# A change to a kernel

A Trainium2 kernel in raw Bass. Each change is traced through the code before it is run; then its result is given, and at the end why.

## The inputs

From the reference program:

~~~python
D_MODEL = 1024
BATCH = 1
SEQ = 512
DEPTH = 2
DA_HEADS = 4
DA_HEAD_DIM = 64
DA_V_DIM = 2 * DA_HEAD_DIM
DA_QK = 2 * DA_HEADS * DA_HEAD_DIM
DA_WIDTH = DA_HEADS * DA_V_DIM
DIL_GROUPS = ((128, 1), (512, 4), (2048, 16))
DB_HEADS = 8
DB_HEAD_DIM = 64
DB_WIDTH = DB_HEADS * DB_HEAD_DIM
N_BRANCH = 2
FFN_HIDDEN = -(-8 * D_MODEL // (3 * 256)) * 256
ROPE_THETA = 10000.0
Q_BLOCK = 128
NORM_EPS = 1e-6
SUBLN_EPS = 1e-5
NEG_INF = -1e30
IN_SIZES = [DA_QK, DA_QK, DA_WIDTH] + [DB_WIDTH] * (3 * len(DIL_GROUPS)) + [N_BRANCH * D_MODEL]
IN_COLS = sum(IN_SIZES)
CHUNK = 64
EPS = 1e-6
NEG_INF_2 = -1e30
N_MIXERS = 4
GROUP_W = D_MODEL // N_MIXERS
D_MIX = N_MIXERS * GROUP_W
HEAD_DIM = 64
POOL_WINDOWS = (2, 4, 8, 16)
N_POOL_GROUPS = len(POOL_WINDOWS)
POOL_GROUP = GROUP_W // N_POOL_GROUPS
CA_HEADS = GROUP_W // HEAD_DIM
CA_LEFT_CHUNKS = 8
CA_MAX_REL = 256
CA_REL_SIZE = CHUNK + CA_MAX_REL
SA_HEADS = GROUP_W // HEAD_DIM
IDX_HEADS = 8
IDX_DIM = 64
MLA_HEADS = 4
def setup_inputs(seed=0):
    out = dict(first_inputs(seed))
    for name, value in second_inputs(seed + 1).items():
        if name != "x":
            out[name + "_2"] = value
    return out
def setup_inputs(seed=0):
    import zlib
    import numpy as np
    out = dict(_drawn_inputs(seed))
    spreads = {}
    factors = {'t5_table_2': 6.379,
     'b_mod_2': 3.206,
     'g_mix_2': 5.669,
     'pool_scale_2': 5.902,
     'ca_rel_2': 6.601,
     'mla_g_cq_2': 8.0,
     'mla_g_ckv_2': 8.0,
     'mla_w_uq_2': 3.475,
     'g_group_2': 5.748,
     'g_ffn_2': 5.739}
    for name, (base, spread) in spreads.items():
        noise = np.random.default_rng([zlib.crc32(name.encode()), seed]).standard_normal(out[name].shape)
        drawn = base * np.exp(spread * noise) if base else spread * noise
        out[name] = jnp.asarray(drawn.astype(out[name].dtype))
    for name, factor in factors.items():
        out[name] = (out[name] * factor).astype(out[name].dtype)
    return out
~~~

## The kernel

This version passes the check below. Parts that the changes do not touch are left out, as marked.

~~~python
import math
from contextlib import ExitStack
import numpy as np
import concourse.bass as bass
from concourse import mybir
F32 = mybir.dt.float32
F32R = mybir.dt.float32r
ACT = mybir.ActivationFunctionType
ALU = mybir.AluOpType
AX = mybir.AxisListType.X
P = 128
DEPTH = 2
SEQ = 512
DM = 1024
KT = DM // P
TT = SEQ // P
# ... lines 17 to 25 left out
CHUNK = 64
HEADS = 4
IDX_HEADS, IDX_DIM = 8, 64
TOPK = min(256, SEQ // 4)
REL = 320
SPAN = 2 * SEQ
PADW = 16
RING = 4
CUTS = 2
# ... lines 35 to 88 left out
        self.at, self.n = {}, 0
# ... lines 90 to 98 left out
    for at, name in enumerate(Z_ORDER[:Z_FRONT]):
# ... lines 100 to 148 left out
        self.loop, self.before = (i, K), self.n
# ... lines 150 to 153 left out
def shared(pool_sem, dve_sem, before=0):
# ... lines 155 to 160 left out
def counted(sem, before=0):
# ... lines 162 to 164 left out
def program(nc, t, out):
    ctx = ExitStack()
    with ctx:
        def sb(name, shape, where=ctx, dtype=F32):
            return where.enter_context(nc.sbuf_tensor(name, shape, dtype))
# ... lines 170 to 173 left out
        def sem(name):
            return ctx.enter_context(nc.semaphore(name))
# ... lines 176 to 178 left out
        w_cut = sems("w_cut", CUTS)
        next_in, next_cut = sems("next_in", CUTS + 1), sems("next_cut", 2)
# ... lines 181 to 222 left out
        const_in, rope_in, pro_pe, pro_ev, pro_sq, pro_row, pro_did, pro_sum, out_sem, scr = (sem(n) for n in (
            "const_in", "rope_in", "pro_pe", "pro_ev", "pro_sq", "pro_row", "pro_did", "pro_sum", "out_done", "scratch_done"))
        pro_root = sem("pro_root")
        pick_in, rows_out = sem("pick_in"), sem("rows_out")
        G, S, T = Ring(G_full, G_read), Ring(S_full, S_read), Ring(T_full, T_read)
        O = Ring(O_full, O_read)
        psG = ctx.enter_context(nc.psum_tensor("psG", [P, 2, 512], F32))
        psS = ctx.enter_context(nc.psum_tensor("psS", [P, 2, 1024], F32))
        psT = ctx.enter_context(nc.psum_tensor("psT", [P, 2, 512], F32))
        modv = sb("modv", [P, DEPTH, MODS])
        tick = sb("tick", [P, 4])
        ident, ones = sb("ident", [P, P]), sb("ones", [P, P])
# ... lines 235 to 239 left out
        xT = sb("xT", [P, KT, SEQ])
        at_h = region("h_words", 2 * KT * SEQ, ctx)
        hHi, hLo = at_h("hHi", 0, KT, SEQ, dtype=F32R), at_h("hLo", KT * SEQ, KT, SEQ, dtype=F32R)
        wring = sb("wring", [P, RING, KT, P])
        wHi, wLo = (sb(n, [P, CUTS, KT, P], dtype=F32R) for n in ("wHi", "wLo"))
        sq = sb("sq", [P, 2, SEQ])
# ... lines 246 to 258 left out
        e_rows = nc.dram_tensor("e_rows", (1 + DEPTH, HEADS, SPAN), F32, kind="Internal").ap()
# ... lines 260 to 267 left out
        def next_loads(sp, first, total=None, slots=range(RING)):
            for j in slots:
                if total is not None:
                    old = max(c for c in range(total) if c % RING == j)
                    sp.wait_ge(w_cut[old % CUTS], old // CUTS + 1)
                sp.dma_start(wring[:, j, :, :], t["w"][first + j]).then_inc(next_in[min(j, CUTS)], 16)
        def next_landed(sp):
            for s in next_in[:CUTS]:
                sp.wait_ge(s, 16)
            sp.wait_ge(next_in[CUTS], 16 * (RING - CUTS))
        def next_high(act, j):
            act.wait_ge(next_in[j], 16)
            act.activation(wHi[:, j, :, :], wring[:, j, :, :], ACT.Copy).then_inc(next_cut[0], 1)
        def next_rest(pool, slots):
            for n, j in enumerate(slots):
                pool.wait_ge(next_cut[0], n + 1)
                pool.tensor_tensor(wLo[:, j, :, :], wring[:, j, :, :], wHi[:, j, :, :], ALU.subtract).then_inc(next_cut[1], 1)
            pool.wait_ge(next_cut[1], CUTS)
        def load_chunk(sp, w, l, c, at=None):
            sp.dma_start(wring[:, c % RING, :, :], w[l, c if at is None else at]).then_inc(w_full[c % RING], 16)
        def next_chunks(sp, w, l, c, times, also=None):
# ... lines 289 to 295 left out
        def cut_high(act, c, i=None, Kc=0):
            until(act, w_full[c % RING], 16 * (c // RING + 1) if i is None else i * (16 * Kc // RING) + 16 * (c // RING + 1))
            act.activation(wHi[:, c % CUTS, :, :], wring[:, c % RING, :, :], ACT.Copy).then_inc(w_high, 1)
# ... lines 299 to 309 left out
        def cut_rest(pool, c, i=None):
            until(pool, w_high, c + 1 if i is None else i * RING + (c + 1))
            pool.tensor_tensor(wLo[:, c % CUTS, :, :], wring[:, c % RING, :, :], wHi[:, c % CUTS, :, :], ALU.subtract).then_inc(w_cut[c % CUTS], 1)
# ... lines 313 to 320 left out
        def gemm(pe, u, c, rhs, kts, i=None, Ku=0, Kc=0, start=True, stop=True, ready=None, used=True):
            pe.wait_ge(w_cut[c % CUTS], c // CUTS + 1 if i is None else i * (Kc // CUTS) + (c // CUTS + 1))
# ... lines 323 to 342 left out
        def rest_pool(pool, n0, src, hi, lo, n, ready, done):
            for j in range(n):
# ... lines 345 to 347 left out
                pool.tensor_tensor(lo(j), src(j), hi(j), ALU.subtract).then_inc(done, 1)
# ... lines 349 to 363 left out
        def norm_act_squares(act, st, tt, src, n, ready=None):
            for j in range(n):
# ... lines 366 to 373 left out
                act.activation(sq[:, st.n % 2, :], src(j), ACT.Square).then_inc(sq_full, 1)
                st.n += 1
            st.ends[st.n - 1] = tt
        def quarter_sums(pe, tt, parts, start=True, stop=True):
            for a in range(TT):
                for j, s in enumerate(parts):
                    mm = pe.matmul(psT[32 * a:32 * a + 32, T.slot(tt), 0:P], ones[:, 0:32], s[:, a * P:(a + 1) * P],
                                   start=start and j == 0, stop=stop and j == len(parts) - 1)
            return mm
        def keep_awake(pe, n, out=None):
            for _ in range(n):
                pe.matmul(psS[:, 0, 0:P] if out is None else out, ident[:, :], ident[:, :], start=True, stop=True)
        def norm_pe_sum(pe, tt, n):
            pe.wait_ge(acc_full, KT * n)
            pe.wait_ge(*T.is_free(tt))
            quarter_sums(pe, tt, (acc, squares[1])).then_inc(T.filled(tt), 1)
        def norm_pe_quarters(pe, tt, q0, n, awake=0):
            pe.wait_ge(*T.is_free(tt))
            for j in range(n):
                pe.wait_ge(sq_full, q0 + j + 1)
                mm = quarter_sums(pe, tt, (sq[:, (q0 + j) % 2, :],), j == 0, j == n - 1)
                mm.then_inc(sq_used if j < n - 1 else T.filled(tt), 1)
                if j < n - 2:
                    keep_awake(pe, awake)
        def norm_pe_spread(pe, tt, r):
            pe.wait_ge(inv_full, r + 1)
            for a in range(TT):
                mm = pe.matmul(psT[:, T.slot(tt), a * P:(a + 1) * P], spread[:, a, :], inv(tt), start=True, stop=True)
            mm.then_inc(rstd_full, 1)
        def norm_act_quarters(act, tt, width=DM):
            act.wait_ge(*T.is_full(tt))
            act.activation(root(tt), psT[:, T.slot(tt), 0:P], ACT.Sqrt, bias=eps[:, 0:1], scale=1.0 / width).then_inc(rms_full, 1)
# ... lines 406 to 408 left out
        def norm_dve_quarters(dve, tt, n, r, begun=False):
# ... lines 410 to 412 left out
            return psT[:, T.slot(tt), :]
        def norm_act_root(act, tt, width, e):
            act.wait_ge(*T.is_full(tt))
            act.activation(rms[:, :], psT[:, T.slot(tt), :], ACT.Sqrt, bias=eps[:, e:e + 1], scale=1.0 / width).then_inc(rms_full, 1)
# ... lines 417 to 422 left out
        at = region("words1", 2 * HID + 4096, blk)
# ... lines 424 to 440 left out
        vT, rot, sl = sq, tmp, tmp
# ... lines 442 to 456 left out
        d_GATE, d_VT, d_Q, d_K, d_OUT, d_V = range(GK_DA)
        g_DL = g_DA + (DA_HEADS - 1) * GK_DA + 3
        g_AB = g_DL + DL_PAIRS * GK_DL
        g_WO = g_AB + 2 * KT
        g_GU = g_WO + KT
        g_DN = g_GU + 2 * FT
        t_N1 = 0
        t_DA = 1
        t_DL = t_DA + TK_DA * DA_HEADS
        t_N2 = t_DL + TK_DL * DL_PAIRS
# ... lines 467 to 543 stand in the diff
                    for k in range(KT):
# ... lines 545 to 570 stand in the diff
                    w = weights_1
                    for s in w_full:
                        sp.sem_inc(s, 16)
                    sp.dma_start(mask[:, :, :], t["mask"]).then_inc(aux_in, 16)
                    sp.dma_start(bmod[:, :], t["v2"][l, :, V2_BMOD:V2_BMOD + MODS]).then_inc(aux_in, 16)
                    next_chunks(sp, w, l, RING, (CH1_GU - RING) // RING + 1)
                    sp.wait_ge(mg_full, 2 + KT)
                    sp.dma_start(cb[:, :], t["c"].unsqueeze(0).to_broadcast([P, DM])).then_inc(cb_in, 16)
                    for n in range(2):
                        sp.dma_start(modw[:, n, :], t["wmod"][l, n]).then_inc(mod_in[n], 16)
                    def mod_weights(i, j):
# ... lines 582 to 585 left out
                    for n in range(2 * FT + 2, MODS):
                        for _ in range(2):
                            sp.wait_ge(w_cut[c % CUTS], (c - RING) // CUTS + 1)
# ... lines 589 to 600 left out
                def _(pe):
# ... lines 602 to 606 left out
                    keep_awake(pe, 5)
                    for j in range(3):
                        gemm(pe, g_Q0 + j, CH1_DA + j, h, all_k, ready=None if j else h_done(0))
                    def attend(i, last):
# ... lines 611 to 617 left out
                        def scores(n):
# ... lines 619 to 622 left out
                            for c in range(2):
                                for k in (kHi, kLo):
                                    mm = pe.matmul(psS[:, S.slot(n), c * 512:(c + 1) * 512], qBoth[:, c, n * P:(n + 1) * P], k[:, c, :],
                                                   start=k is kHi, stop=k is kLo)
                            mm.then_inc(S.filled(n), 1)
                        def turn(n):
# ... lines 629 to 631 left out
                            for c in range(TT):
                                mm = pe.transpose(psT[:, T.slot(u), c * P:(c + 1) * P], Ad[:, n % 2, c * P:(c + 1) * P], ident[:, :])
# ... lines 634 to 641 left out
                        for c in range(TT):
                            mm = pe.transpose(psG[:, G.slot(v), c * P:(c + 1) * P], vT[:, 0, c * P:(c + 1) * P], ident[:, :])
# ... lines 644 to 650 left out
                        if last:
                            pe.wait_ge(*G.is_free(o, i, GK_DA))
                            keep_awake(pe, 10, psG[:, G.slot(o), 0:P])
                        turn(1)
                        if last:
                            keep_awake(pe, 9, psG[:, G.slot(o), 0:P])
# ... lines 657 to 786 left out
                def _(act):
                    st = Squares()
                    credits(act, T)
                    act.sem_inc(w_high, CUTS)
# ... lines 791 to 825 left out
                    def attend(i, last):
# ... lines 827 to 867 left out
                        act.activation(sq[:, 1, :], psG[:, G.slot(u), :], ACT.Square).then_inc(osq_full, 1)
# ... lines 869 to 885 left out
                    act.wait_ge(rows_out, 16)
                    def local(i, last):
                        for o, r, n in ((e_copies[l + 1], e_rows[l + 1], HEADS),
                                        (e_copies[0, bass.ds(l * half, half)], e_rows[0, bass.ds(l * half, half)], half)):
                            act.dma_start(o[:, bass.ds(i * (part * SPAN), part * SPAN)].rearrange("h (p m) -> h p m", p=part),
                                          r.unsqueeze(1).to_broadcast([n, part, SPAN])).then_inc(scr, 16)
# ... lines 892 to 927 left out
                        def out_T(n):
                            u = t_DL + 2 + 2 * n
                            for part, a, b in ((0, 0, SEQ), (1, SEQ, DL_KEYS)):
                                act.wait_ge(*T.is_full(u + part, i, TK_DL))
                                act.activation(PTl[:, n % 3, a:b], psT[:, T.slot(u + part), 0:b - a], ACT.Copy).then_inc(T.emptied(u + part), 1)
# ... lines 933 to 967 left out
                    norm_act_squares(act, st, t_N3, lambda j: xT[:, j, :], KT, lambda j: act.wait_ge(*shared(x_full, xd_full)(j)))
# ... lines 969 to 987 left out
                    norm_act_squares(act, st, t_X, tiles(xT), KT, lambda j: act.wait_ge(*shared(x_full, xd_full, 1)(j)))
                    norm_act_quarters(act, t_X)
                @block.gpsimd
                def _(pool):
                    def add_branch(buf, n0):
                        for j in range(KT):
# ... lines 994 to 996 left out
                            pool.tensor_tensor(xT[:, j, :], xT[:, j, :], buf[:, j, :], ALU.add).then_inc(x_full, 1)
# ... lines 998 to 1009 left out
                def _(dve):
# ... lines 1011 to 1016 left out
                    def normed(tt, r, gain, n, begun=False):
                        rstd = norm_dve_quarters(dve, tt, r, 2 * n, begun)
                        def rest(j):
                            dve.wait_ge(h_high, KT * n + j + 1)
                            dve.tensor_tensor(hLo[:, j, :], kept(whole)(j), hHi[:, j, :], ALU.subtract).then_inc(hd_full, 1)
                        for j in range(KT):
                            dve.scalar_tensor_tensor(kept(whole)(j), xT[:, j, :], vec[:, gain + j:gain + j + 1], rstd,
                                                     ALU.mult, ALU.mult).then_inc(tmp_full, 1)
# ... lines 1025 to 1065 left out
                    dve.wait_ge(rows_out, 16)
# ... lines 1067 to 1074 left out
                    def attend(i, last):
# ... lines 1076 to 1080 left out
                        def combine(n):
# ... lines 1082 to 1089 left out
                            dve.scalar_tensor_tensor(Ad[:, s, :], Pd[:, s, 1, :], stat[:, s, 6:7], Ad[:, s, :], ALU.mult, ALU.add).then_inc(a_full, 1)
# ... lines 1091 to 1114 left out
                        dve.scalar_tensor_tensor(oaT[:, i, :], oaT[:, i, :], sub_g, rstd[:, :], ALU.mult, ALU.mult).then_inc(o_full, 1)
# ... lines 1116 to 1121 left out
                    with dve.Fori(0, DL_PAIRS) as i:
# ... lines 1123 to 1129 left out
                        def largest(n):
# ... lines 1131 to 1136 left out
                            dve.tensor_scalar(stat[:, s, 1:2], stat[:, s, 0:1], -1.0, None, ALU.mult).then_inc(nb_full, 1)
                        def norm(n):
                            until(dve, p_full, i * UK + (4 * DA_HEADS + n + 1))
                            did(dve.reciprocal(stat[:, n % 2, 3:4], stat[:, n % 2, 2:3]))
                            dve.tensor_scalar(Pm[:, n % 3, :], Pm[:, n % 3, :], stat[:, n % 2, 3:4], None, ALU.mult).then_inc(a_full, 1)
# ... lines 1142 to 1147 left out
                    for j in range(DA_HEADS):
                        dve.wait_ge(o_high, j + 1)
                        dve.tensor_tensor(oaLo[:, j, :], oaT[:, j, :], oaHi[:, j, :], ALU.subtract).then_inc(o_rest, 1)
                    with dve.Fori(0, 2) as i:
                        did.enter(i, 8)
                        for j in range(4):
                            until(dve, sg_full, i * 4 + j + 1)
                            for b in range(2):
                                u = g_AB + 2 * j + b
                                until(dve, *G.is_full(u, i, 8))
                                dve.tensor_tensor(t2[:, b, :], psG[:, G.slot(u), :], sgs[:, j % 2, b, :], ALU.mult).then_inc(G.emptied(u), 1)
# ... lines 1159 to 1163 left out
                            dve.tensor_tensor(hLo[:, k, :], t2[:, 0, :], hHi[:, k, :], ALU.subtract).then_inc(mg_full, 1)
                            until(dve, mg_full, i * 4 + j + 3)
                        did.leave(2)
                    def branch(g0, tt, r, gain, n, buf):
                        add_none(dve, did)
                        with dve.Fori(0, 2) as i:
                            did.enter(i, 4)
                            for j in range(4):
# ... lines 1172 to 1176 left out
                                dve.tensor_tensor(squares[j % 2], buf[:, i * 4 + j, :], buf[:, i * 4 + j, :], ALU.mult).then_inc(acc_full, 1)
# ... lines 1178 to 1180 left out
                        for j in range(KT):
                            b = kept(buf)(j)
                            dve.scalar_tensor_tensor(b, buf[:, j, :], vec[:, gain + j:gain + j + 1], rstd, ALU.mult, ALU.mult).then_inc(tmp_full, 1)
                            if j in BY_DVE:
                                dve.wait_ge(tmp_full, KT * (2 * n + 1) + j + 1)
                                dve.tensor_tensor(xT[:, j, :], xT[:, j, :], b, ALU.add).then_inc(xd_full, 1)
# ... lines 1187 to 1191 left out
                    def modulate(j, i=None):
                        until(dve, mod_in[j % 2], 16 * (j // 2 + 1) if i is None else i * 32 + 16 * (j // 2 + 1))
                        did(dve.memset(tick[:, 2:3], 0.0))
                        dve.tensor_tensor_reduce(modw[:, j % 2, :], modw[:, j % 2, :], cb[:, :], 1.0, 0.0, ALU.mult, ALU.add,
                                                 small[:, 9 + j % 4:10 + j % 4]).then_inc(mod_used, 1)
                    dve.wait_ge(cb_full, 1)
                    with dve.Fori(0, FT // 2) as i:
                        did.enter(i, 7)
                        for j in range(2):
# ... lines 1201 to 1203 left out
                            dve.tensor_tensor(sl[:, j, :], sl[:, j, :], psG[:, G.slot(u), :], ALU.mult).then_inc(G.emptied(u), 1)
# ... lines 1205 to 1207 left out
                            dve.tensor_tensor(hidLo[:, k, :], sl[:, j, :], hidHi[:, k, :], ALU.subtract).then_inc(hid_full, 1)
# ... lines 1209 to 1223 left out
        at = region("words2", 28064, blk)
# ... lines 1225 to 1230 left out
        Vca, Vsa, Vml = at("Vca", 10752, TT, HEADS, 65), at("Vsa", 11808, TT, 65), at("Vml", 22656, TT, HEADS, 65)
# ... lines 1232 to 1235 left out
        T_tab = at("T_tab", 15904, HEADS, SEQ)
# ... lines 1237 to 1249 left out
        rec, var, rs = sb("rec", [P, 2, HEADS], blk), sb("var", [P, 16], blk), sb("rs", [P, 16], blk)
        half, r_col = sb("half", [P, 1], blk), sb("r_col", [P, TT], blk)
        vT = sq
# ... lines 1253 to 1256 left out
        m_qn, m_qr, m_qrot, m_kn, m_v, m_pool = 0, 512, 768, 1024, 1280, 1536
        g, tr, o = mixing_uses()
        done = list(DONE_AT.values())
        z_pos = {name: n for n, name in enumerate(Z_ORDER)}
        g_GU2 = g.n
        g_DN2 = g_GU2 + 2 * FT
        t_N1, t_N2, t_X = tr["N1"], tr["N2"], tr["X"]
        q_CQ, q_CK, q_N2 = 0, 2, 3
        s_KR, s_IDX = 0, 2
        NI = IDX_HEADS * (TT - 1)
        s_ATT = s_IDX + NI
# ... lines 1268 to 1274 stand in the diff
                    w = weights_2
                    def chunk(c):
                        sp.wait_ge(w_cut[c % CUTS], (c - RING) // CUTS + 1)
                        load_chunk(sp, w, l, c)
                    for s in w_full:
                        sp.sem_inc(s, 16)
                    for dst, src in ((kr_pick[:, :, :], t["kr_pick"]), (c16[:, :], t["rope16c"]), (s16[:, :], t["rope16s"]),
                                     (mw[:, :], t["mw"][l]), (pool_scale[:, :], t["pool_scale"][l]), (inv_n[:, :, :], t["inv_n"]),
                                     (gfin[:, :], t["g_final"])):
                        sp.dma_start(dst, src).then_inc(aux_in, 16)
                    for c in range(RING, 2 * RING):
                        chunk(c)
                    sp.wait_ge(scr, 32 * DEPTH * DL_PAIRS)
# ... lines 1288 to 1298 left out
                    next_loads(sp, l * CH2 + (DEPTH * CH1 + CH2), CH2, (1, 2, 3, 0))
# ... lines 1300 to 1302 left out
                def _(pe):
# ... lines 1304 to 1308 left out
                    keep_awake(pe, 5)
# ... lines 1310 to 1316 left out
                    def turn_values(name):
# ... lines 1318 to 1320 left out
                        for c in range(TT):
                            mm = pe.transpose(psT[:, T.slot(u), c * P:(c + 1) * P], vT[:, n % 2, c * P:(c + 1) * P], ident[:, :])
                        mm.then_inc(T.filled(u), 1)
                    def index_scores(n):
# ... lines 1325 to 1332 left out
                        for b in range(2):
                            u = s_IDX + 2 * n + b
                            pe.matmul(psS[:, S.slot(u), 0:nk], iq[64 * b:64 * b + 64, hp, qt * P:(qt + 1) * P],
                                      ik[64 * b:64 * b + 64, 0:nk], start=True, stop=True).then_inc(S.filled(u), 1)
                    for at, name in enumerate(Z_ORDER[:Z_FRONT]):
# ... lines 1338 to 1344 left out
                        if at == 3:
                            turn_values("v6")
                            pe.wait_ge(aux_in, 112)
                            for b in range(2):
                                pe.wait_ge(*S.is_free(s_KR + b))
                                pe.matmul(psS[:, S.slot(s_KR + b), 0:512], kr_pick[:, b, :], vT[:, 0, :], start=True, stop=True)\
                                  .then_inc(S.filled(s_KR + b), 1)
                    turn_values("v15")
                    def scores(p):
# ... lines 1354 to 1369 left out
                        for b in range(2):
                            u = s_ATT + 2 * p + b
                            mm = pe.matmul(psS[:, S.slot(u), 0:nk], q[64 * b:64 * b + 64, :], k[64 * b:64 * b + 64, :],
# ... lines 1373 to 1375 left out
                        if kind == "ml":
                            for b in range(2):
                                u, r = s_ATT + 2 * p + b, 64 * b + 32 * hp
                                pe.matmul(psS[:, S.slot(u), 0:nk], qr[r:r + 32, cols], kr[r:r + 32, 0:nk], start=False, stop=True)\
# ... lines 1380 to 1513 left out
                def _(act):
# ... lines 1515 to 1528 left out
                    act.sem_inc(w_high, CUTS)
# ... lines 1530 to 1565 left out
                    def index_relu(n):
# ... lines 1567 to 1570 left out
                        act.activation(relu[:, n % 4, 0:nk], psS[:, S.slot(s_IDX + n), 0:nk], ACT.Relu).then_inc(S.emptied(s_IDX + n), 1)
# ... lines 1572 to 1583 left out
                    def out_T(p):
                        nk = P * (pair(p)[1] + 1)
                        for n in (2 * p, 2 * p + 1):
                            act.wait_ge(*T.is_full(tr[n]))
                            act.activation(PT[:, n % 4, 0:nk], psT[:, T.slot(tr[n]), 0:nk], ACT.Copy).then_inc(T.emptied(tr[n]), 1)
# ... lines 1589 to 1610 left out
                    for s in range(STEPS + 1):
# ... lines 1612 to 1640 left out
                        if s in (5, 6):
                            j, name = s - 5, ("CQ", "CK")[s - 5]
                            act.wait_ge(*T.is_full(tr[name]))
                            act.activation(c_sum[:, j, :], psT[:, T.slot(tr[name]), 0:P], ACT.Copy).then_inc(T.emptied(tr[name]), 1)
# ... lines 1645 to 1673 left out
                def _(pool):
# ... lines 1675 to 1704 left out
                    pool.tensor_tensor(mw[:, m_pool:m_pool + 2 * P], mw[:, m_pool:m_pool + 2 * P], pool_scale[:, :], ALU.mult).then_inc(scale_full, 1)
                    for c in range(CUTS, Z_FRONT + CUTS):
                        cut_rest(pool, c)
                    def combine(n):
                        _, qt, hp = pair(n // 2)
# ... lines 1710 to 1714 left out
                    sums = window_sums()
                    for s in range(STEPS + 1):
                        if s - 1 in TILE_AT:
                            c = CH2_Z + z_pos[TILE_AT[s - 1]] + CUTS
                            cut_rest(pool, c)
                            pool.wait_ge(w_cut[c % CUTS], c // CUTS + 1)
# ... lines 1721 to 1725 left out
                        if s == 9:
                            pool.wait_ge(tab_in, 16)
                            pool.memset(T_tab[0:CHUNK, :, SEQ - CHUNK:SEQ], FAR).then_inc(t5_full, 1)
# ... lines 1729 to 1743 left out
                def _(dve):
# ... lines 1745 to 1753 left out
                    def scaled(tt, r, n, col):
                        rstd = norm_dve_quarters(dve, tt, r, n, begun=not n)
                        def rest(j):
                            dve.wait_ge(h_high, KT * n + j + 1)
                            dve.scalar_tensor_tensor(hLo[:, j, :], kept(whole)(j), modc[:, col + j:col + j + 1], hHi[:, j, :],
                                                     ALU.add, ALU.subtract).then_inc(hd_full, 1)
                        for j in range(KT):
                            dve.scalar_tensor_tensor(kept(whole)(j), xT[:, j, :], gains[:, n, j:j + 1], rstd, ALU.mult, ALU.mult).then_inc(z_full, 1)
# ... lines 1762 to 1779 left out
                    def take(r):
# ... lines 1781 to 1784 left out
                        if r % ROUNDS == ROUNDS - 1:
                            dve.tensor_scalar(s, s, FILL, FAR, ALU.not_equal, ALU.mult).then_inc(pen_full, 1)
                    dve.wait_ge(aux_in, 112)
                    for b, table in enumerate((c16, s16)):
                        dve.wait_ge(*S.is_full(s_KR + b))
                        dve.tensor_tensor(tmp[:, b, :], psS[:, S.slot(s_KR + b), 0:512], table[:, :], ALU.mult).then_inc(S.emptied(s_KR + b), 1)
# ... lines 1791 to 1814 left out
                    def add_out(name, j):
                        u = g[name]
                        dve.wait_ge(*G.is_full(u))
                        dve.scalar_tensor_tensor(xT[:, j, :], psG[:, G.slot(u), :], modc[:, 2 * KT + j:2 * KT + j + 1], xT[:, j, :],
                                                 ALU.mult, ALU.add).then_inc(G.emptied(u), 1)
# ... lines 1820 to 1834 left out
                    def mix(name):
# ... lines 1836 to 1840 left out
                        else:
                            s = psO(u)[:, 0:65 * HEADS].rearrange("p (h d) -> p h d", h=HEADS)
                            did(dve.reciprocal(rec[:, n % 2, :].unsqueeze(2), s[:, :, 64:65]))
                            dve.tensor_tensor(y.rearrange("p (h d) -> p h d", h=HEADS), s[:, :, 0:64],
                                              rec[:, n % 2, :].unsqueeze(2).to_broadcast([P, HEADS, 64]), ALU.mult).then_inc(O.emptied(u), 1)
# ... lines 1846 to 1853 left out
                    for s in range(STEPS + 1):
# ... lines 1855 to 1858 left out
                        if s == 8:
                            dve.wait_ge(*T.is_full(tr["SQ"]))
                            for j in range(2):
                                dve.scalar_tensor_tensor(cq[:, j, :], cq[:, j, :], vec2[:, V2_GCQ + j:V2_GCQ + j + 1], psT[:, T.slot(tr["SQ"]), :],
                                                         ALU.mult, ALU.mult).then_inc(z2_full, 1)
# ... lines 1864 to 1866 left out
                            dve.scalar_tensor_tensor(ckv[:, :], ckv[:, :], vec2[:, V2_GCKV:V2_GCKV + 1], psT[:, T.slot(tr["SK"]), :],
                                                     ALU.mult, ALU.mult).then_inc(z2_full, 1)
# ... lines 1869 to 1872 left out
                            for j, (name, table) in enumerate((("qr", c16), ("qrot", s16))):
                                u = g[name]
                                dve.wait_ge(*G.is_full(u))
                                dve.scalar_tensor_tensor(sq[:, j, :], psG[:, G.slot(u), :], -(96 ** -0.5), table[:, :],
                                                         ALU.mult, ALU.mult).then_inc(G.emptied(u), 1)
                            for name in ("qr", "qrot"):
                                dve.wait_ge(*G.is_read(g[name]))
                            dve.tensor_tensor(qr[:, :], sq[:, 0, :], sq[:, 1, :], ALU.add).then_inc(z2_full, 1)
# ... lines 1881 to 1895 left out
                    def add_branch(g0, col, n):
                        add_none(dve, did)
                        with dve.Fori(0, 2) as i:
                            did.enter(i, 4)
                            for j in range(4):
                                add_square(dve, did, j)
                                until(dve, *G.is_full(g0 + j, i, 4))
                                xk = xT[:, i * 4 + j, :]
                                dve.scalar_tensor_tensor(xk, psG[:, G.slot(g0 + j), :], modc[:, bass.ds(i * 4 + (col + j), 1)], xk,
                                                         ALU.mult, ALU.add).then_inc(G.emptied(g0 + j), 1)
                                until(dve, *G.is_read(g0 + j, i, 4))
                                dve.tensor_tensor(squares[j % 2], xk, xk, ALU.mult).then_inc(acc_full, 1)
# ... lines 1908 to 1910 left out
                    with dve.Fori(0, FT // 2) as i:
                        did.enter(i, 2)
                        for j in range(2):
# ... lines 1914 to 1916 left out
                            dve.tensor_tensor(tmp[:, j, :], tmp[:, j, :], psG[:, G.slot(u), :], ALU.mult).then_inc(G.emptied(u), 1)
# ... lines 1918 to 1920 left out
                            dve.tensor_tensor(hidLo[:, k, :], tmp[:, j, :], hidHi[:, k, :], ALU.subtract).then_inc(hid_full, 1)
# ... lines 1922 to 1925 left out
        with nc.Block() as block:
            rows = [psS[:, 0, :], psS[:, 1, :], psG[:, :, :].rearrange("p a b -> p (a b)"), psT[:, :, :].rearrange("p a b -> p (a b)")]
            @block.scalar
            def _(act):
                for k in range(0, KT, 2):
                    act.activation(x_out[:, k, :], xT[:, k, :], ACT.Copy, scale=gfin[:, k:k + 1]).then_inc(h_high, 1)
                for a in (0, 2):
                    act.wait_ge(o_full, a + 1)
                    act.wait_ge(rs_full, 1)
                    act.activation(o_sb[:, a, :], rows[a], ACT.Copy, scale=r_col[:, a:a + 1]).then_inc(o_high, 1)
            @block.tensor
            def _(pe):
                pe.transpose(psT[:, 1, 0:P], inv(0), ident[:, :]).then_inc(rstd_full, 1)
                for k in range(KT):
                    pe.wait_ge((h_high, h_full)[k % 2], k // 2 + 1)
                    for a in range(TT - 1):
                        mm = pe.transpose(rows[a][:, k * P:(k + 1) * P], x_out[:, k, a * P:(a + 1) * P], ident[:, :])
# ... lines 1943 to 1945 left out
                for k in range(KT):
                    mm = pe.transpose(rows[TT - 1][:, k * P:(k + 1) * P], x_out[:, k, (TT - 1) * P:TT * P], ident[:, :])
                mm.then_inc(o_full, 1)
            @block.vector
            def _(dve):
                def scaled_tile(k):
                    dve.tensor_scalar(x_out[:, k, :], xT[:, k, :], gfin[:, k:k + 1], None, ALU.mult).then_inc(h_full, 1)
# ... lines 1953 to 1957 left out
                dve.tensor_copy(r_col[:, :], psT[:, 1, 0:P].rearrange("p (a b) -> p a b", a=TT)[:, :, 0]).then_inc(rs_full, 1)
                dve.wait_ge(rs_full, 1)
                for a in (1, 3):
                    dve.wait_ge(o_full, a + 1)
                    dve.tensor_scalar(o_sb[:, a, :], rows[a], r_col[:, a:a + 1], None, ALU.mult).then_inc(o_rest, 1)
            @block.sync
            def _(sp):
# ... lines 1965 to 1969 left out
def constants():
    f = np.float32
    pos = np.arange(SEQ, dtype=f)
    p = np.arange(P)
    inv = (1.0 / (10000.0 ** (np.arange(0, 64, 2, dtype=np.float64) / 64))).astype(f)
    ang = pos[None, :] * inv[p % 32][:, None]
    c, s = np.cos(ang), np.where(p[:, None] % 64 < 32, -np.sin(ang), np.sin(ang))
    inv16 = (10000.0 ** (-np.arange(16) / 16.0)).astype(f)
    ang = pos[None, :] * inv16[p % 16][:, None]
    c16, s16 = np.cos(ang), np.where(p[:, None] % 32 < 16, -np.sin(ang), np.sin(ang))
    i, r, j = p[:, None, None], np.arange(DL)[None, :, None], np.arange(SEQ)[None, None, :]
    near = np.abs(DL * i + r - j) <= BAND
    k = np.arange(P)[None, None, :]
# ... lines 1983 to 1995 stand in the diff
    kr_pick = (p[:, None, None] == src[None, :, :]).astype(f)
    return {
        "ident": np.eye(P, dtype=f),
# ... lines 1999 to 2008 stand in the diff
def columns(v):
    return v.reshape(-1, P).T
def layout(a):
    f = np.float32
    t = constants()
    t["x"] = a["x"][0]
    w = np.zeros((DEPTH * (CH1 + CH2) + RING, P, KT, P), f)
    w1, w2 = w[:DEPTH * CH1].reshape(DEPTH, CH1, P, KT, P), w[DEPTH * CH1:-RING].reshape(DEPTH, CH2, P, KT, P)
    v1 = np.zeros((DEPTH + 1, P, V1), f)
    for l in range(DEPTH):
# ... lines 2019 to 2049 left out
        for at, name in ((V1_MIXPRE, "norm_mix_pre"), (V1_MIXPOST, "norm_mix_post"), (V1_FFNPRE, "norm_ffn_pre"),
                         (V1_FFNPOST, "norm_ffn_post"), (V1_SUBLN, "subln_g")):
            c = columns(a[name][l])
            v1[l, :, at:at + c.shape[1]] = c
        v1[l, :, V1_LINIT] = 0.8 - 0.6 * math.exp(-0.3 * l)
        v1[l, :, V1_LINIT + 1] = 1.0 - (0.8 - 0.6 * math.exp(-0.3 * l))
        v1[l, :, V1_LAM:] = a["lam"][l].reshape(1, -1)
    t["w"], t["v1"] = w, v1
    v2 = np.zeros((DEPTH + 1, P, V2), f)
    mw = np.zeros((DEPTH, P, MW), f)
    half = (np.arange(32) + 16) % 32
    for l in range(DEPTH):
        wi = a["w_in_2"][l]
        blank = np.zeros((DM, 24), f)
# ... lines 2064 to 2066 left out
        r = np.arange
# ... lines 2068 to 2084 left out
        for at, v in ((V2_BMOD, a["b_mod_2"]), (V2_GMIX, a["g_mix_2"]), (V2_POOL, a["pool_scale_2"]),
                      (V2_GCQ, a["mla_g_cq_2"]), (V2_GCKV, a["mla_g_ckv_2"]), (V2_GGRP, a["g_group_2"]),
                      (V2_GFFN, a["g_ffn_2"])):
# ... lines 2088 to 2090 left out
        both = np.zeros((2, P, P), f)
        for g in range(4):
            at = 64 * (g % 2)
            both[g // 2, at:at + 64, at:at + 64] = a["pool_w_2"][l, g]
        by_k = lambda w: w.reshape(2, P, -1).transpose(1, 0, 2).reshape(P, -1)
        mw[l] = np.concatenate([
            by_k(uq[:, :, 0:64].reshape(256, 256)), by_k(uq[:, ROPE_ROWS, 64:96].reshape(256, P)),
            by_k(uq[:, ROPE_ROWS][:, :, 64 + half].reshape(256, P)), ukv[:, :, 0:64].reshape(P, 256), ukv[:, :, 64:128].reshape(P, 256),
            both.transpose(1, 0, 2).reshape(P, 2 * P)], axis=1)
    t["v2"], t["mw"] = v2, mw
    t["pool_scale"] = np.broadcast_to(a["pool_scale_2"][:, None, :], (DEPTH, P, 2 * P))
# ... lines 2102 to 2111 stand in the diff
    from concourse.bass_utils import run_bass_kernel_spmd
    arrays = layout({k: np.asarray(v) for k, v in inputs.items()})
    nc = bacc.Bacc("TRN2", target_bir_lowering=False, num_devices=1)
    t = {k: nc.dram_tensor(f"in_{k}", v.shape, F32, kind="ExternalInput").ap() for k, v in arrays.items()}
    out = nc.dram_tensor("out", (SEQ, DM), F32, kind="ExternalOutput").ap()
    program(nc, t, out)
    r = run_bass_kernel_spmd(nc, [{f"in_{k}": v for k, v in arrays.items()}], core_ids=[0])
    return r.results[0]["out"].reshape(1, SEQ, DM)
~~~

## The check

Each version is built for the chip and then run in the instruction-level simulator with its race detector on. The run must end, and the outputs must be finite and agree with the reference within bounds. A version can fail by a data race, a semaphore race, a deadlock, NaN or inf, wrong values, a read of memory that it has not written, or a refusal by the build. The simulator fills memory that was never written with NaN and refuses most reads of bytes that still belong to an earlier tile.

## Change 1, to the kernel above

~~~diff
--- before.py
+++ after.py
@@ -467,77 +467,66 @@
         t_N3, t_N4, t_X = t_N2 + 1, t_N2 + 2, t_N2 + 3
         s_DL = DA_HEADS * 4
         xin_sb = at("xin_sb", 0, TT, DM)
-        t5, t5_pick = at("t5", 4096, HEADS), at("t5_pick", 4104, SPAN)
-        ca_rel, ca_flip = at("ca_rel", 5128, DEPTH, 3, HEADS), at("ca_flip", 5152, 3, REL)
-        e_sb = at("e_sb", 8224, 1 + DEPTH, SPAN)
-        REL_AT = SEQ - 1 - (REL - CHUNK)
-        ROWS = 2 + DEPTH
+        e_in, e_sb = at("e_in", 8192, P), at("e_sb", 8192 + P, P)
+        E_ROWS = (1 + DEPTH) * HEADS * SPAN // P
         banks = [psT[:, 0, :], psT[:, 1, :], psG[:, 0, :], psG[:, 1, :]] + [psS[:, n // 2, 512 * (n % 2):512 * (n % 2) + 512] for n in range(4)]
         with nc.Block() as block:
             @block.sync
             def _(sp):
-                sp.dma_start(ident[:, :], t["ident"]).then_inc(const_in, 16)
                 for a in range(TT):
                     sp.dma_start(xin_sb[:, a, :], t["x"][a * P:(a + 1) * P, :]).then_inc(xin[a], 16)
                 next_loads(sp, 0, slots=range(CUTS))
-                sp.dma_start(t5[0:32, :], t["t5"]).then_inc(pick_in, 16)
-                sp.dma_start(t5_pick[0:32, :], t["t5_pick"]).then_inc(pick_in, 16)
-                sp.dma_start(ca_rel[:, :, :, :], t["ca_rel"].rearrange("l p k h -> p l k h")).then_inc(pick_in, 16)
-                sp.dma_start(ca_flip[:, :, :], t["ca_flip"]).then_inc(pick_in, 16)
+                sp.dma_start(e_in[0:E_ROWS, :], t["e"]).then_inc(pick_in, 16)
                 sp.dma_start(ropec[:, :], t["ropec"]).then_inc(rope_in, 16)
                 sp.dma_start(ropes[:, :], t["ropes"]).then_inc(rope_in, 16)
                 sp.dma_start(vec[:, :], t["v1"][0]).then_inc(rope_in, 16)
                 sp.dma_start(vec2[:, :], t["v2"][0]).then_inc(rope_in, 16)
                 next_loads(sp, 0, slots=range(CUTS, RING))
+                sp.wait_ge(pro_row, 1)
+                sp.dma_start(e_rows.rearrange("n h (a b) -> (n h a) b", b=P), e_sb[0:E_ROWS, :]).then_inc(rows_out, 16)
                 sp.wait_ge(rope_in, 64)
                 next_landed(sp)
-                sp.wait_ge(pro_ev, KT + ROWS)
-                sp.dma_start(e_rows.rearrange("n h m -> h n m"), e_sb[0:HEADS, :, :]).then_inc(rows_out, 16)
             @block.vector
             def _(dve):
                 did = Chain(dve, pro_did)
+                did(dve.memset(ones[:, :], 1.0))
                 dve.memset(eps[:, 0:1], NORM_EPS)
                 dve.memset(eps[:, 1:2], SUBLN_EPS)
                 dve.memset(tick[:, :], 0.0)
-                did(dve.memset(ones[:, :], 1.0))
                 did(dve.memset(spread[:, :, :], 0.0))
                 for a in range(TT):
                     did(dve.memset(spread[32 * a:32 * a + 1, a, :], 1.0))
                 for k in range(KT):
                     dve.wait_ge(pro_pe, k + 1)
                     dve.tensor_copy(xT[:, k, :], banks[k]).then_inc(pro_ev, 1)
-                for n in range(2):
-                    dve.wait_ge(pro_row, n + 1)
-                    dve.tensor_scalar(e_sb[0:HEADS, 0, 512 * n:512 * n + 512], psS[0:HEADS, 0, 512 * n:512 * n + 512], -1.0, None, ALU.mult).then_inc(pro_ev, 1)
+                dve.wait_ge(pick_in, 16)
+                dve.tensor_scalar(e_sb[0:E_ROWS, :], e_in[0:E_ROWS, :], -1.0, None, ALU.mult).then_inc(pro_row, 1)
                 dve.wait_ge(pro_root, 1)
                 dve.reciprocal(inv(0), root(0))
-                end = REL_AT + REL
-                for n in range(DEPTH):
-                    e = e_sb[0:HEADS, 1 + n, :]
-                    dve.wait_ge(pro_row, n + 3)
-                    did(dve.tensor_scalar(e[:, REL_AT:end], psS[0:HEADS, 1, 512 * n:512 * n + REL], -1.0, None, ALU.mult))
-                    did(dve.tensor_copy(e[:, 0:REL_AT], e[:, REL_AT:REL_AT + 1].to_broadcast([HEADS, REL_AT])))
-                    dve.tensor_copy(e[:, end:SPAN], e[:, end - 1:end].to_broadcast([HEADS, SPAN - end])).then_inc(pro_ev, 1)
             @block.scalar
             def _(act):
+                act.dma_start(ident[:, :], t["ident"]).then_inc(const_in, 16)
                 act.preload_act_table(ACT.Sqrt)
                 for k in range(KT):
-                    act.wait_ge(pro_ev, k + 1)
+                    act.wait_ge(pro_pe, k + 1)
                     if k >= 2:
                         act.wait_ge(pro_sum, k - 1)
-                    act.activation(sq[:, k % 2, :], xT[:, k, :], ACT.Square).then_inc(pro_sq, 1)
-                    if k in (KT - 4, KT - 2):
-                        next_high(act, (k - (KT - 4)) // 2)
+                    act.activation(sq[:, k % 2, :], banks[k], ACT.Square).then_inc(pro_sq, 1)
                 act.wait_ge(pro_sum, KT)
                 act.activation(root(0), psT[:, 0, 0:P], ACT.Sqrt, bias=eps[:, 0:1], scale=1.0 / DM).then_inc(pro_root, 1)
             @block.gpsimd
             def _(pool):
-                next_rest(pool, (0, 1))
+                for j in range(CUTS):
+                    pool.wait_ge(next_in[j], 16)
+                    pool.tensor_copy(wHi[:, j, :, :], wring[:, j, :, :]).then_inc(next_cut[0], 1)
+                    pool.wait_ge(next_cut[0], j + 1)
+                    pool.tensor_tensor(wLo[:, j, :, :], wring[:, j, :, :], wHi[:, j, :, :], ALU.subtract).then_inc(next_cut[1], 1)
+                pool.wait_ge(next_cut[1], CUTS)
             @block.tensor
             def _(pe):
-                def sums(k):
-                    pe.wait_ge(pro_sq, k + 1)
-                    quarter_sums(pe, 0, (sq[:, k % 2, :],), k == 0, k == KT - 1).then_inc(pro_sum, 1)
+                pe.wait_ge(pro_did, 1)
+                for _ in range(9):
+                    pe.matmul(banks[KT - 1][:, 0:P], ones[:, :], ones[:, :], start=True, stop=True)
                 pe.wait_ge(const_in, 16)
                 for a in range(TT):
                     pe.wait_ge(xin[a], 16)
@@ -545,26 +534,16 @@
                         mm = pe.transpose(banks[k][:, a * P:(a + 1) * P], xin_sb[:, a, k * P:(k + 1) * P], ident[:, :])
                         if a == TT - 1:
                             mm.then_inc(pro_pe, 1)
-                pe.wait_ge(pro_did, 2 + TT)
-                for k in range(KT - 2):
-                    sums(k)
-                pe.wait_ge(pro_ev, KT)
-                pe.wait_ge(pick_in, 64)
-                for n in range(2):
-                    pe.matmul(psS[0:HEADS, 0, 512 * n:512 * n + 512], t5[0:32, :], t5_pick[0:32, 512 * n:512 * n + 512],
-                              start=True, stop=True).then_inc(pro_row, 1)
-                sums(KT - 2)
-                sums(KT - 1)
-                for n in range(DEPTH):
-                    for j in range(3):
-                        rows = min(P, REL - j * P)
-                        at = REL - j * P - rows
-                        mm = pe.matmul(psS[0:HEADS, 1, 512 * n + at:512 * n + at + rows], ca_rel[0:rows, n, j, :],
-                                       ca_flip[0:rows, j, at:at + rows], start=True, stop=True)
-                    mm.then_inc(pro_row, 1)
-                pe.wait_ge(pro_sum, KT)
+                for k in range(KT):
+                    pe.wait_ge(pro_sq, k + 1)
+                    if k < 2:
+                        pe.wait_ge(pro_ev, k + 1)
+                    mm = quarter_sums(pe, 0, (sq[:, k % 2, :],), k == 0, k == KT - 1)
+                    mm.then_inc(pro_sum, 1)
+                    if 2 <= k < KT - 1:
+                        keep_awake(pe, 1, psT[:, 1, 0:P])
         nc.all_engine_barrier(sems_to_clear=layer_sems)
-        with nc.Fori(0, DEPTH) as l:
+        for l in range(DEPTH):
             with nc.Block() as block:
                 @block.sync
                 def _(sp):
@@ -1268,7 +1247,7 @@
         first_sparse = PAIRS // 3 * 4 + 4
         def psO(u):
             return psS[:, O.slot(u), 512:1024]
-        with nc.Fori(0, DEPTH) as l:
+        for l in range(DEPTH):
             with nc.Block() as block:
                 @block.sync
                 def _(sp):
@@ -1983,13 +1962,6 @@
     mid = np.broadcast_to(np.abs(i - k) <= BAND, (P, DL, P))
     far = np.broadcast_to((i - k) % 4 == 0, (P, DL, P))
     mask = np.where(np.concatenate([near, mid, far], axis=2), f(0), f(NEG))
-    rel = np.arange(SPAN) - (SEQ - 1)
-    n = np.abs(rel)
-    large = 8 + (np.log(np.maximum(n, 1).astype(f) / f(8)) / f(math.log(16)) * f(8)).astype(np.int32)
-    bucket = np.where(rel > 0, 16, 0) + np.where(n < 8, n, np.minimum(large, 15))
-    t5_pick = (np.arange(32)[:, None] == bucket[None, :]).astype(f)
-    ca_flip = np.zeros((3 * P, REL), f)
-    ca_flip[:REL] = np.eye(REL)[::-1]
     wins = np.array([2, 4, 8, 16])[(p[:, None] // 64 + 2 * np.arange(2)[None, :])]
     inv_n = f(1) / np.minimum(np.arange(SEQ)[None, None, :] + 1, wins[:, :, None]).astype(f)
     src = np.stack([p % 32, (p + 16) % 32]) + 96
@@ -1999,10 +1971,16 @@
         "mask": mask.astype(f),
         "ropec": c.astype(f), "ropes": s.astype(f),
         "rope16c": c16.astype(f), "rope16s": s16.astype(f),
-        "t5_pick": t5_pick, "ca_flip": np.ascontiguousarray(ca_flip.reshape(3, P, REL).transpose(1, 0, 2)),
         "inv_n": inv_n.astype(f),
         "kr_pick": kr_pick,
     }
+def buckets():
+    f = np.float32
+    rel = np.arange(SPAN) - (SEQ - 1)
+    n = np.abs(rel)
+    large = 8 + (np.log(np.maximum(n, 1).astype(f) / f(8)) / f(math.log(16)) * f(8)).astype(np.int32)
+    bucket = np.where(rel > 0, 16, 0) + np.where(n < 8, n, np.minimum(large, 15))
+    return bucket
 def column_tile(w, cols):
     part = w[:, cols] if not isinstance(cols, int) else w[:, cols:cols + P]
     return part.reshape(-1, P, P).transpose(1, 0, 2)
@@ -2102,10 +2080,9 @@
     t["wmod"] = a["w_mod_2"].transpose(0, 2, 1).reshape(DEPTH, MODS, P, DM)
     t["c"] = a["c_2"][0]
     t["g_final"] = columns(a["g_final_2"])
-    t["t5"] = a["t5_table_2"]
-    rel = np.zeros((DEPTH, 3 * P, HEADS), f)
-    rel[:, :REL] = a["ca_rel_2"].transpose(0, 2, 1)
-    t["ca_rel"] = rel.reshape(DEPTH, 3, P, HEADS).transpose(0, 2, 1, 3)
+    at = SEQ - 1 - (REL - CHUNK)
+    rows = [a["t5_table_2"][buckets()].T] + [np.pad(r[:, ::-1], ((0, 0), (at, SPAN - at - REL)), mode="edge") for r in a["ca_rel_2"]]
+    t["e"] = np.stack(rows).reshape(-1, P)
     return {k: np.ascontiguousarray(v, dtype=f) for k, v in t.items()}
 def kernel(**inputs):
     import concourse.bacc as bacc
~~~

### Trace

1. Hunks in order.
- Tensors: `t5`, `t5_pick`, `ca_rel`, `ca_flip` and the old `e_sb` go. `e_in` takes words 8192..8319 and `e_sb` words 8320..8447 of `words1`. `E_ROWS` = 3*4*1024/128 = 96.
- SP: the `ident` load leaves, four pick loads become one, and the `e_rows` store waits on `pro_row`.
- DVE: the `ones` memset comes first, and the row arithmetic becomes one negation.
- ACT: loads `ident`, and squares straight from `banks[k]` after `pro_pe`.
- Pool: makes `wHi` and `wLo` for j = 0, 1.
- PE: 9 warm matmuls into `banks[7]`, sums with `pro_ev` waits for k < 2, and filler matmuls in `psT[:, 1, 0:P]`.
- Both layer loops become Python `range`.
- Host: `t["e"]` and `buckets()` replace the two one-hot tables.

2. Host values. `t5_table_2[buckets()].T` is (4, 1024), the selection the one-hot matmul made. The old transpose(0,2,1) shows each `ca_rel_2[l]` as (4, 320). `at` = 511-256 = 255 and the right pad is 1024-255-320 = 449. Old code put the reversed row at 255..574, copied element 255 to the left and 574 to the right; `mode="edge"` does that. The stack (3,4,1024) reshapes to (96,128). What remains of `constants()` uses none of the removed `rel`, `n`, `large`.

3. Device rows. Partition (n*4+h)*8+a holds 128 elements, and `"n h (a b) -> (n h a) b"` sends it to the same flat place of (3,4,1024). All three tables are negated, as before. `e_in` is read after `pick_in` 16, its only load. `e_sb` is read after `pro_row` 1, attached to the negation. Both accesses start at partition 0 and the partition counts agree.

4. Are those bytes reused too soon? `xin_sb` ends at 4096. The store to `e_rows` may still run after the prologue, as it could before. New `e_sb` words 8320..8447 lie inside the old 8224..11295, which layer code could not overwrite early under the old version either, assuming its tensors cover all partitions. The layer has `dve.wait_ge(rows_out, 16)` and `act.wait_ge(rows_out, 16)`. `e_in`'s DMA and reader are finished before the barrier, so its 32 words below 8224 have no late reader.

5. Warm matmuls. `pe.wait_ge(pro_did, 1)`: the old threshold 2+TT = 6 counted ones, spread and four spread cells, so the first `did` is now `ones`. The output is `psS[:, 1, 512:640]`, one bank. The later transposes into `banks[7]` come from the same engine, in order, before any reader.

6. First sums, k = 0. PE writes `psT[:, 0, 0:P]` in four quadrants, the bytes of `banks[0]`. Readers are DVE's copy (`pro_ev` 1) and ACT's square (`pro_sq` 1). Both are awaited, so this closes.
k = 1 waits `pro_ev` 2 and `pro_sq` 2.
k = 2 adds a filler write to `psT[:, 1, 0:P]`; both readers of `banks[1]` are already awaited. The filler is in another bank and cannot clear the written bits of the open sum.
k = 7 has no filler; ACT then waits `pro_sum` 8 and reads bank 0.

7. The `sq` buffer. ACT at k = 2 waits `pro_sum` 1, so slot 0 has been consumed; at k = 7 it waits 6, so k = 5's slot has been read. PE waits `pro_sq` k+1. There is no circular wait: k = 0 and 1 need only `pro_pe` and DVE.

8. Do ACT and DVE now read one bank together? Both wait `pro_pe` k+1, and nothing orders `act.activation(sq[...], banks[k])` against `dve.tensor_copy(xT[:, k, :], banks[k])`. The Trainium skill (PSUM page) says two engines in one bank and quadrant collide on silicon even when both only read. The old code had ACT read `xT` after `pro_ev`. The check here is the simulator's race detector; neither access writes, so the values cannot depend on order. Whether the detector models collision between reads is not shown. This remains an open hazard for B.

9. `eps`. Its memsets carry no increment, but the `did`-chained spread memset follows them on the DVE and precedes the copies whose `pro_ev` PE awaits before `pro_sum` 8. They also preceded a chained memset before. `spread` is first used after the barrier.

10. Pool. `next_in[0]` and `next_in[1]` receive 16 each. `tensor_copy` writes F32R; Pool already writes F32R in `wLo`. All operands are SBUF. `next_cut[0]` reaches j+1 before the subtraction reads `wHi`, so the Q7 ordering rule is kept. Any rounding difference in hi is returned by lo = w - hi. The final `next_cut[1]` wait at 2 completes it.

11. Removed waits at the end. PE drops `pro_ev` KT and its last `pro_sum` wait; ACT holds `pro_sum` 8. DVE's last instruction, `reciprocal(inv(0))`, has no increment, and SP no longer waits on a later DVE one. The first layer reads it after `nc.all_engine_barrier`; an all-engine barrier is described as drain plus wait on the engines, so the reciprocal and the last `xT` copies are complete. `next_landed` still awaits every ring load.

12. SP order: the `pro_row` wait depends on DVE, which depends on `xin`, `pick_in`, `ident` and PE. All their loads are issued before that wait or on ACT, so no hang arises.

13. Loops. `l` becomes 0, 1. Printed uses include `w[l, c]`, `t["v2"][l, ...]`, `e_copies[l + 1]`, `bass.ds(l * half, half)` and `l * CH2 + ...`; each is valid with an int. At l = 1 the second prefetch starts at 2*CH1 + 2*CH2, and the RING padding chunks exist. The `scr` target 32*DEPTH*DL_PAIRS matches two increments of 16 per pair per layer. The tail lines that clear layer semaphores are left out; the cleared set is the same if they stand inside the body.

14. Weighing. No certain fault appears. The riskiest new access is ACT's square from `banks[k]`: PE's overwrite of bank 0 is closed by `pe.wait_ge(pro_ev, k + 1)` with `pro_sq`, while the shared read with DVE is harmless to values and fails only if the detector counts collisions between reads. The unrolled loops' unseen tail comes second. The forecast is a pass, with B as the main alternative.

Verdict before the run: it passes the check (chance of passing: 75 in 100).

### Result

The version failed with a data race.

~~~text
PsumBankConflict: PSUM bank conflict (core 0): Activation READ(psT) and the earlier DVE READ(psT) both use PSUM bank 6, partitions 0-31, and nothing orders them: the earlier instruction is DVE instruction #10 and engine Activation is only synchronized with DVE instructions through #1.
Prior Instruction I-119 : DVE TensorCopy wait:S[pro_pe]>=1 out=[dt.float32@xT_set:[[4096, 128], [1, 512]]] in=[dt.float32@psT_set:[[1024, 128], [1, 512]]]  update:S[pro_ev]++1
Current Instruction I-143 : ACT Activation wait:S[pro_pe]>=1 out=[dt.float32@sq_set:[[1024, 128], [1, 512]]] in=[dt.float32@psT_set:[[1024, 128], [1, 512]], 0, 1, 0] func=ActivationFunctionType.Square  update:S[pro_sq]++1
~~~

## Trying a fix

Step 8 found this unordered pair. Both engines name `wait:S[pro_pe]>=1`: DVE #10 copies `banks[0]` to `xT`, the Activation squares the same psT bytes, and its DVE ordering reaches only #1. The Activation must also follow DVE's `pro_ev` increment, for every k.

~~~diff
--- before.py
+++ after.py
@@ -509,5 +509,5 @@
                 act.preload_act_table(ACT.Sqrt)
                 for k in range(KT):
-                    act.wait_ge(pro_pe, k + 1)
+                    act.wait_ge(pro_ev, k + 1)
                     if k >= 2:
                         act.wait_ge(pro_sum, k - 1)
~~~

`pro_ev` k+1 follows DVE's read of `banks[k]`, and DVE already waited for `pro_pe` k+1, so both the transpose and the copy precede the square. DVE may then read the next bank only. No cycle arises, since DVE's copies never wait on ACT, and PE still awaits `pro_sq` before reusing bank 0. No count or space changes. The main remaining risk is a fault hidden by this one, perhaps in the unrolled loops' omitted lines. Chance of passing: 86 in 100.

The patched version passed the check.

The run confirms that `pro_ev` k+1 orders the two readers; it was not run on a chip. The patch cures the fault, keeps the square's PSUM source and gives up only ACT's freedom to square a bank before DVE has copied it. The forecast's "DVE may then read the next bank only" is false: DVE's copies never wait for ACT, so DVE may be at any later bank or past the copies. PE's `pro_ev` waits for k < 2 are now redundant, since `pro_sq` k+1 implies them.

## Why change 1 failed

The Trainium skill's PSUM page gives the rule: two engines may not be in one PSUM bank and 32-partition quadrant at once, reads against reads included. Before the change ACT waited for `pro_ev` k+1 and read `xT[:, k, :]` in SBUF, so its square came after the copy and touched no PSUM.

The chip would be exposed too (not run). The skill reports `PSUM_COLLISION`, status 1004, and mostly wrong data for ScalarE and VectorE reads that overlap in one bank and quadrant, so `xT` and the sums could be corrupted.

The trace in hindsight. Step 8 found the exact pair and the missing order, then misjudged it: "neither access writes, so the values cannot depend on order". The page it cited says that colliding readers mostly get wrong data. It also left open whether the detector flags such pairs; the result shows that it does.

Step 14 repeated the error with "harmless to values" and ranked a certain missing order below a pass.

Step 6 is sound for PE's overwrite only: its waits order PE after both readers, never the readers against each other. The second worry, the unrolled loops' unseen tail, is unchanged in the patched version and did no harm in the check.

To carry over. When a change moves an engine's source from an SBUF copy back to the PSUM bank being copied, check that a semaphore orders the two readers. On trn2 reads by two engines that overlap in time in one bank and quadrant collide just as a read and a write do.
